# A change to a kernel

A Trainium2 kernel in Tile. Each change is traced through the code before it is run; then its result is given, and at the end why.

## The inputs

From the reference program:

~~~python
D_MODEL = 2048
BATCH = 1
SEQ = 256
DEPTH = 1
DEC_BATCH = 8
DEC_SEQ = 16
PAST_LEN = 128
CHUNK = 64
D_POOL = D_MODEL
POOL_WINDOWS = (2, 4, 8, 16)
N_POOL_GROUPS = len(POOL_WINDOWS)
POOL_GROUP = D_POOL // N_POOL_GROUPS
POOL_KEEP = max(POOL_WINDOWS) - 1
D_INNER = 2 * D_MODEL
SSD_HEAD_DIM = 64
SSD_HEADS = D_INNER // SSD_HEAD_DIM
SSD_GROUPS = 8
HEADS_PER_GROUP = SSD_HEADS // SSD_GROUPS
D_STATE = 128
CONV_W = 4
D_CONV = D_INNER + 2 * SSD_GROUPS * D_STATE
SSD_CHUNK = CHUNK
NORM_GROUP = D_INNER // SSD_GROUPS
D_FF = 4 * D_MODEL
N_BRANCH = 2
OFF_POOL = 0
OFF_Z = OFF_POOL + D_POOL
OFF_XBC = OFF_Z + D_INNER
OFF_DT = OFF_XBC + D_CONV
OFF_GATE = OFF_DT + SSD_HEADS
IN_COLS = OFF_GATE + N_BRANCH * D_MODEL
EPS = 1e-6
kernel_name = 'hybrid_pool_ssd_stream_step'
_drawn_inputs = setup_inputs
def setup_inputs(seed: int = 0) -> dict:
    key = jax.random.key(seed)
    ks = jax.random.split(key, 24)
    f32 = jnp.float32
    nrm = lambda k, shape, s: jax.random.normal(k, shape, f32) * s
    dt0 = jnp.exp(jax.random.uniform(ks[9], (DEPTH, SSD_HEADS), f32, math.log(1e-3), math.log(1e-1)))
    return {
        'x_prompt': nrm(ks[0], (BATCH, SEQ, D_MODEL), 1.0),
        'x_sample': nrm(ks[1], (DEC_BATCH, DEC_SEQ, D_MODEL), 1.0),
        'state_pool': nrm(ks[2], (DEPTH, DEC_BATCH, POOL_KEEP, D_POOL), 1.0),
        'state_conv': nrm(ks[3], (DEPTH, DEC_BATCH, CONV_W - 1, D_CONV), 1.0),
        'state_ssm': nrm(ks[4], (DEPTH, DEC_BATCH, SSD_HEADS, SSD_HEAD_DIM, D_STATE), 0.1),
        'w_in': nrm(ks[5], (DEPTH, D_MODEL, IN_COLS), D_MODEL ** -0.5),
        'pool_w': nrm(ks[6], (DEPTH, N_POOL_GROUPS, POOL_GROUP, POOL_GROUP), POOL_GROUP ** -0.5),
        'pool_scale': 1.0 + nrm(ks[7], (DEPTH, D_POOL), 0.1),
        'conv_w': nrm(ks[8], (DEPTH, CONV_W, D_CONV), CONV_W ** -0.5),
        'conv_b': nrm(ks[10], (DEPTH, D_CONV), 0.01),
        'dt_bias': dt0 + jnp.log(-jnp.expm1(-dt0)),
        'a_log': jnp.log(jax.random.uniform(ks[11], (DEPTH, SSD_HEADS), f32, 1.0, 16.0)),
        'd_skip': 1.0 + nrm(ks[12], (DEPTH, SSD_HEADS), 0.1),
        'ssd_norm': 1.0 + nrm(ks[13], (DEPTH, D_INNER), 0.1),
        'w_pool_proj': nrm(ks[14], (DEPTH, D_POOL, D_MODEL), D_POOL ** -0.5),
        'w_ssd_proj': nrm(ks[15], (DEPTH, D_INNER, D_MODEL), D_INNER ** -0.5),
        'w_out': nrm(ks[16], (DEPTH, D_MODEL, D_MODEL), D_MODEL ** -0.5),
        'g_mix_pre': 1.0 + nrm(ks[17], (DEPTH, D_MODEL), 0.1),
        'g_mix_post': 1.0 + nrm(ks[18], (DEPTH, D_MODEL), 0.1),
        'w_up': nrm(ks[19], (DEPTH, D_MODEL, D_FF), D_MODEL ** -0.5),
        'w_down': nrm(ks[20], (DEPTH, D_FF, D_MODEL), D_FF ** -0.5),
        'g_mlp_pre': 1.0 + nrm(ks[21], (DEPTH, D_MODEL), 0.1),
        'g_mlp_post': 1.0 + nrm(ks[22], (DEPTH, D_MODEL), 0.1),
    }
def setup_inputs(seed=0):
    import zlib
    import numpy as np
    out = dict(_drawn_inputs(seed))
    spreads = {}
    factors = {'conv_b': 3.425}
    for name, (base, spread) in spreads.items():
        noise = np.random.default_rng([zlib.crc32(name.encode()), seed]).standard_normal(out[name].shape)
        drawn = base * np.exp(spread * noise) if base else spread * noise
        out[name] = __import__('jax').numpy.asarray(drawn.astype(out[name].dtype))
    for name, factor in factors.items():
        out[name] = (out[name] * factor).astype(out[name].dtype)
    return out
~~~

## The kernel

This version passes the check below. Parts that the changes do not touch are left out, as marked.

~~~python
from contextlib import ExitStack, nullcontext
import concourse.bass as bass
import concourse.tile as tile
from concourse import mybir
F32 = mybir.dt.float32
F32R = mybir.dt.float32r
I32 = mybir.dt.int32
AF = mybir.ActivationFunctionType
ALU = mybir.AluOpType
PSUM = bass.MemoryType.PSUM
DRAM = bass.MemoryType.DRAM
P = 128
T = 384
TP = 256
NB = 8
TS_ = 16
DM = 2048
KD = DM // P
# ... lines 19 to 24 left out
C_IDENT, C_ONES, C_MASK, C_CM, C_BM = 0, 128, 256, 768, 1024
C_RC, C_SCAN, C_END = 1032, 1096, 1504
V_GPRE, V_GMLP, V_PSC, V_CW, V_CB, V_NRM, V_DSK, V_DTB, V_ALOG, V_END = 0, 16, 32, 48, 240, 288, 320, 352, 353, 384
def build(ctx, tc, io):
    nc = tc.nc
    v, s, te, gp, sy = nc.vector, nc.scalar, nc.tensor, nc.gpsimd, nc.sync
    consts = ctx.enter_context(tc.tile_pool(name="consts", bufs=1))
    wpool = ctx.enter_context(tc.tile_pool(name="wpool", bufs=3))
    psm = ctx.enter_context(tc.tile_pool(name="psm", bufs=2, space=PSUM))
    pss = ctx.enter_context(tc.tile_pool(name="pss", bufs=6, space=PSUM))
    dram = ctx.enter_context(tc.tile_pool(name="dram", bufs=1, space=DRAM))
    cst = consts.tile([P, C_END], F32, name="cst")
    onesr = consts.tile([P, P], F32R, name="onesr")
    vec = consts.tile([P, V_END], F32, name="vec")
    ident = cst[:, C_IDENT : C_IDENT + P]
    ones = cst[:, C_ONES : C_ONES + P]
    def mmtile(name):
        return psm.tile([P, 512], F32, tag="mm", name=name)
    def sstile(name):
        return pss.tile([P, 512], F32, tag="ss", name=name)
    def behind(ins):
        return nullcontext() if ins is None else tc.issue_after(ins.ins)
    def wfetch(src, name):
        w = wpool.tile([P, 1024], F32, tag="w", name=f"w_{name}")
        sy.dma_start(w, src)
        return w, name
    def wsplit(f):
        w, name = f
        h = wpool.tile([P, 1024], F32R, tag="wh", name=f"wh_{name}")
        l = wpool.tile([P, 1024], F32R, tag="wl", name=f"wl_{name}")
        s.activation(h, w, AF.Copy)
        v.tensor_tensor(l, w, h.bitcast(F32), ALU.subtract)
# ... lines 57 to 66 stand in the diff
    def half(o, q, wl_, rhs):
        h, l = wl_
        with behind(last[0] if chain[0] else None):
            for k in range(8):
                i = q * 8 + k
                c = slice(k * P, k * P + P)
                ins = mm3(o, h[:, c], l[:, c], rhs[i][0], rhs[i][1], i == 0, i == len(rhs) - 1)
        last[0] = ins
    queue, ready = [], []
    def take(src, name):
        if not queue and not ready:
            return wload(src, name)
        while queue and len(ready) < 3:
            ready.append((queue[0][1], wload(*queue.pop(0))))
        got, hl = ready.pop(0)
        assert got == name, (got, name)
        return hl
    def proj(units, rhs, name):
        o = bank[0](f"pj_{name}")[:, :T]
# ... lines 86 to 92 stand in the diff
            t = slice(b * P, b * P + P)
            c = slice(k2 * 512, k2 * 512 + 512)
            mh, ml = lhs[k][0][:, t], lhs[k][1][:, t]
            te.matmul(o[b], mh, wh[:, c], start=k == 0, stop=False)
            te.matmul(o[b], mh, wl[:, c], start=False, stop=False)
            last[0] = te.matmul(o[b], ml, wh[:, c], start=False, stop=k == nk - 1)
        for kp in range(n - tail):
            wh, wl = take(*units[kp])
            with behind(last[0] if chain[0] else None):
                for k2 in range(2):
                    for b in range(3):
                        mm(b, wh, wl, kp * 2 + k2, k2)
            if hook and kp in hook:
                hook[kp]()
        w = [wload(*units[kp]) for kp in range(n - tail, n - own)]
        for kp in range(n - own, n):
            f, name = wfetch(*units[kp])
            h = pool.tile([P, 1024], F32R, name=f"eh_{name}")
            l = pool.tile([P, 1024], F32R, name=f"el_{name}")
            s.activation(h, f, AF.Copy)
            v.tensor_tensor(l, f, h.bitcast(F32), ALU.subtract)
# ... lines 114 to 121 stand in the diff
    def newton(y, a, hm):
        v.tensor_scalar(y.bitcast(I32), hm.bitcast(I32), -0.5, MAGIC - 2.0**22 - 2.0**30, ALU.mult, ALU.add)
        for _ in range(3):
            v.tensor_tensor(a, y, y, ALU.mult)
            v.tensor_tensor(a, a, hm, ALU.mult)
            v.scalar_tensor_tensor(out=y, in0=a, scalar=1.5, in1=y, op0=ALU.add, op1=ALU.mult)
        return y
    def norm_bc(pool, sumsq, n, name, after=None):
        h = pool.tile([P, T], F32R, tag="nr", name=f"nh_{name}", bufs=2)
        l = pool.tile([P, T], F32R, tag="nr", name=f"nl_{name}", bufs=2)
        s.activation(h, sumsq, AF.Copy)
        v.tensor_tensor(l, sumsq, h.bitcast(F32), ALU.subtract)
        o = sstile(f"bc_{name}")[:, :T]
        with behind(after):
            te.matmul(o, onesr, h, start=True, stop=False)
            te.matmul(o, onesr, l, start=False, stop=True)
        hm = sumsq
        v.tensor_scalar(hm, o, -0.5 / n, -0.5 * EPS, ALU.mult, ALU.add)
        a = pool.tile([P, T], F32, tag="nr", name=f"na_{name}", bufs=2)
        y = pool.tile([P, T], F32, tag="nr", name=f"ny_{name}", bufs=2)
        return newton(y, a, hm)
# ... lines 143 to 149 left out
    win = io["w_in"]
# ... lines 151 to 153 left out
    small = main.enter_context(tc.tile_pool(name="small", bufs=1, side="right"))
    xgp = main.enter_context(tc.tile_pool(name="xgp", bufs=1, side="right"))
# ... lines 156 to 159 left out
    pa = pha.enter_context(tc.tile_pool(name="pha", bufs=2, reuse_waits="tile"))
# ... lines 161 to 163 left out
    wt = sstile("warm_o")
    for _ in range(NWARM):
        te.matmul(wt, warm[:, :P], warm, start=True, stop=True)
    x0 = pa.tile([P, KD + T], F32, name="x0g", bufs=1)
    sy.dma_start(x0, io["x0g"])
    xr.append(x0[:, KD:])
    eu, xs3 = {}, []
    def eload(k, n):
        w = wpool.tile([P, 1024], F32, tag="w", name=f"w_e{k}")[:, : n * T]
        sy.dma_start(w.rearrange("p (k n) -> p k n", k=n), io["w_e"][k : k + n].rearrange("k p n -> p k n"))
        eu[k] = w, n
    def xload(k):
        x = pa.tile([P, T], F32, name=f"x{k}", bufs=1)
        sy.dma_start(x, io["xT"][k])
        xr.append(x)
    def tload(b):
        x = pa.tile([P, DM], F32, name=f"xt{b}", bufs=1)
        sy.dma_start(x, io["x_tok"][b])
        xs3.append(x)
# ... lines 183 to 185 left out
    for k in range(2, KD, 2):
# ... lines 187 to 191 left out
    f0 = wfetch(in_units(4)[0], "p3_0")
    sy.dma_start(ident, io["cst"][:, C_IDENT : C_IDENT + P])
    tload(2)
    f1 = wfetch(in_units(4)[1], "p3_1")
    sy.dma_start(cst[:, P:], io["cst"][:, P:])
    sy.dma_start(vec, io["vec"])
    def xsplit(k):
# ... lines 199 to 201 left out
        g1 = x0[:, k : k + 1]
        s.activation(h, x, AF.Copy, scale=g1)
        v.scalar_tensor_tensor(out=l, in0=x, scalar=g1, in1=h.bitcast(F32), op0=ALU.mult, op1=ALU.subtract)
        xg.append((h, l))
    early = [sstile(f"pj_p{n}")[:, :T] for n in range(3)]
    turn = [None]
    def esplit(k):
        w, n = eu[k]
        h = wpool.tile([P, 1024], F32R, tag="wh", name=f"wh_e{k}")[:, : n * T]
        l = wpool.tile([P, 1024], F32R, tag="wl", name=f"wl_e{k}")[:, : n * T]
        if k == 0:
            v.tensor_copy(h, w)
        else:
            turn[0] = s.activation(h, w, AF.Copy)
        v.tensor_tensor(l, w, h.bitcast(F32), ALU.subtract)
        return h, l
    def eprod(k, j, hl):
        h, l = hl
        col = lambda n: slice(j * T + n * P, j * T + n * P + P)
        xh, xl = xg[k]
        if k == 0:
            for a, b in ((h, xh), (h, xl), (l, xh)):
                for n in range(3):
                    te.matmul(early[n], a[:, col(n)], b, start=a is h and b is xh, stop=False)
            return
        for n in range(3):
            last[0] = mm3(early[n], h[:, col(n)], l[:, col(n)], xh, xl, False, k == KD - 1)
    sx, hx, ax = (pa.tile([P, 3], F32, name=f"{n}x", bufs=1) for n in ("s", "h", "a"))
    def square(b, ins):
        with behind(ins):
            s.activation(xs3[b], xs3[b], AF.Square, accum_out=sx[:, b : b + 1])
# ... lines 233 to 236 left out
    for k in range(2, KD, 2):
# ... lines 238 to 242 left out
        if k in (10, 14):
            square((k - 10) // 4, turn[0])
    ps3 = sstile("pj_p3")[:, :T]
    early.append(ps3)
    half(ps3, 0, wsplit(f0), xg)
    square(2, None)
    half(ps3, 1, wsplit(f1), xg)
    dgh = pa.tile([P, 3, P], F32R, name="dgh", bufs=1)
    dgl = pa.tile([P, 3, P], F32R, name="dgl", bufs=1)
    v.tensor_scalar(hx, sx, -0.5 / DM, -0.5 * EPS, ALU.mult, ALU.add)
    newton(yx, ax, hx)
    for b in range(3):
        y1 = yx[:, b : b + 1]
        v.tensor_scalar(dgh[:, b, :], ident, y1, None, ALU.mult)
        v.scalar_tensor_tensor(
            out=dgl[:, b, :], in0=ident, scalar=y1, in1=dgh[:, b, :].bitcast(F32), op0=ALU.mult, op1=ALU.subtract
        )
    bc = sstile("bc_x")[:, :T]
    te.matmul(bc, onesr, dgh.rearrange("p b t -> p (b t)"), start=True, stop=False)
    te.matmul(bc, onesr, dgl.rearrange("p b t -> p (b t)"), start=False, stop=True)
# ... lines 263 to 266 left out
    with tc.tile_pool(name="phc", bufs=1, reuse_waits="tile") as pc, tc.tile_pool(name="phc2", bufs=2, reuse_waits="tile") as pc2:
        pst = pc.tile([P, KD, NB, 15], F32, name="pst")
        gp.dma_start(pst, io["state_pool"])
        bufs = []
        for i in range(2):
            b = pc.tile([P, 640], F32, name=f"pbuf{i}")[:, :519]
            gp.memset(b[:, :15], 0.0)
            bufs.append(b)
        A = [
            (pc.tile([P, T], F32R, name=f"ah{n}"), pc.tile([P, T], F32R, name=f"al{n}")) for n in range(KD)
        ]
        dd = [[None] * 4 for _ in range(4)]
        def pool_tile(gi, k4):
# ... lines 280 to 285 left out
            v.tensor_tensor(pv, ps[:, :TP], rstd[:, :TP], ALU.mult)
            v.tensor_tensor(
                sv[:, :, 15:],
                ps[:, TP:].rearrange("p (b t) -> p b t", b=NB),
                rstd[:, TP:].rearrange("p (b t) -> p b t", b=NB),
# ... lines 291 to 296 left out
            gp.dma_start(io["new_pool"][k], stg)
            cur, sh = bf, 1
            while sh < w:
                nx = pc2.tile([P, 519], F32, tag="win", name=f"win{k}_{sh}")
                lo = 2 * sh - 1
                v.tensor_tensor(nx[:, lo:], cur[:, lo:], cur[:, lo - sh : 519 - sh], ALU.add)
                cur, sh = nx, sh * 2
            d = pc2.tile([P, T], F32, tag="d", name=f"d{k}")
            v.scalar_tensor_tensor(
                out=d[:, :TP], in0=cur[:, 15:271], scalar=1.0 / w, in1=pv, op0=ALU.mult, op1=ALU.subtract
            )
            v.scalar_tensor_tensor(
                out=d[:, TP:].rearrange("p (b t) -> p b t", b=NB),
# ... lines 310 to 313 left out
                op1=ALU.subtract,
# ... lines 315 to 317 left out
            v.tensor_tensor(d[:, :16], d[:, :16], pv[:, :16], ALU.subtract)
            h = pc.tile([P, T], F32R, tag=f"dh{k4}", name=f"dh{k}", bufs=1)
            l = pc.tile([P, T], F32R, tag=f"dl{k4}", name=f"dl{k}", bufs=1)
            s.activation(h, d, AF.Copy)
            v.tensor_tensor(l, d, h.bitcast(F32), ALU.subtract)
            dd[gi][k4] = (h, l)
        def pool_map(gi, after=None):
            for hf in range(2):
                h, l = wload(io["pool_w"][gi, hf], f"pw{gi}_{hf}")
                for n2 in range(2):
                    n = gi * 4 + hf * 2 + n2
                    o = sstile(f"pw{n}")[:, :T]
                    with behind(after):
                        for k in range(4):
                            c = slice((n2 * 4 + k) * P, (n2 * 4 + k + 1) * P)
                            mm3(o, h[:, c], l[:, c], dd[gi][k][0], dd[gi][k][1], k == 0, k == 3)
                    ah, al = A[n]
                    sc = vec[:, V_PSC + n : V_PSC + n + 1]
# ... lines 336 to 339 left out
        def gate_a(nb):
            o = three(f"pj_ga{nb}")
            sg = pc2.tile([P, 3, 512], F32, tag="sg", name=f"sg{nb}", bufs=1)
            def done(b):
# ... lines 344 to 346 left out
        def pool_out(nb, sg):
            o = three(f"pj_pp{nb}")
            def done(b):
# ... lines 350 to 352 left out
        def dt_phase(pb):
# ... lines 354 to 356 left out
                hl = wpool.tile([P, 8, 2, NH], F32R, tag="wh", name=f"wh_dt{q}")
# ... lines 358 to 398 left out
            last = cs[:, :, TS_ - 1 : TS_]
# ... lines 400 to 412 left out
        def dt_turn(srcs):
            for r in range(2):
                part = srcs[r * 8 : r * 8 + 8]
# ... lines 416 to 430 left out
        for nb in range(4):
# ... lines 432 to 436 left out
    def gate_b(nb, pool, tag, hook=None):
# ... lines 438 to 440 left out
        def done(b):
# ... lines 442 to 444 left out
    with tc.tile_pool(name="phd", bufs=2, reuse_waits="tile") as pd, tc.tile_pool(
        name="phd1", bufs=1, reuse_waits="tile"
    ) as pd1:
# ... lines 448 to 455 left out
        for i in range(2):
            bst.append(pd1.tile([P, 4, P], F32R, name=f"bst{i}"))
# ... lines 458 to 479 left out
        def conv(ui, c, tag, nb):
            return taps(conv_in(ui, c), c, tag, nb)
# ... lines 482 to 527 left out
        def t_yT(S):
            S.Ys = []
            for q in range(2):
                Y = sstile(f"Y{S.nm}_{q}")
                i = te.transpose(Y[:, TP:T], S.yis[:, q], ident)
                S.Ys.append(Y)
            return i
        def t_Y(S):
            for q, Y in enumerate(S.Ys):
                for sb, e0, c0, n in ((0, 0, 0, TP), (1, TP, P, P), (2, T, TP, P)):
                    for c in range(4):
                        i = te.matmul(
# ... lines 540 to 544 left out
                            skip_group_check=True,
                        )
            return i
        def t_pp(S, py):
            S.pp = py[:, :256]
            for q in range(2):
                for b in range(2):
                    for c in range(4):
                        c4 = slice(c * 32, c * 32 + 32)
                        i = te.matmul(
# ... lines 555 to 561 left out
        def bside(D):
            D.Bk = pd.tile([P, 2, P], F32, tag="Bk", name=f"Bk{D.g}")
            s.copy(D.Bk.rearrange("p b n -> p (b n)"), D.tr[:, :TP])
            Bhl = pd.tile([P, 2, P], F32R, tag="Bhl", name=f"Bhl{D.g}", bufs=1)
            s.activation(Bhl[:, 0, :], D.tr[:, TP:T], AF.Copy)
            v.tensor_tensor(Bhl[:, 1, :], D.tr[:, TP:T], Bhl[:, 0, :].bitcast(F32), ALU.subtract)
# ... lines 568 to 576 left out
        def cside(D):
            D.Cm = pd.tile([P, 2, P], F32, tag="Cm", name=f"Cm{D.g}")
            v.tensor_tensor(
                D.Cm,
                D.CT[:, TP:].unsqueeze(1).to_broadcast([P, 2, P]),
# ... lines 582 to 587 left out
        def xside(S):
# ... lines 589 to 606 left out
            s.activation(xhl[:, 0], S.xdw[:, :, 2, :], AF.Copy)
            v.tensor_tensor(xhl[:, 1], S.xdw[:, :, 2, :], xhl[:, 0].bitcast(F32), ALU.subtract)
# ... lines 609 to 617 left out
        def eside(S, q):
            if q == 0:
                S.E = pd.tile([P, 4, 512], F32, tag="E", name=f"E{S.nm}", bufs=1)
            for hh in (q * 2, q * 2 + 1):
                ch = S.cbcs[q][:, hh % 2]
                s.activation(S.E[:, hh, P:TP], ch[:, P:TP], AF.Exp, bias=tok[:, 9, S.h0 + hh : S.h0 + hh + 1])
                for b, e0 in enumerate((0, TP, T)):
                    s.activation(
# ... lines 626 to 629 left out
                        scale=-1.0,
                    )
            Eq = S.E[:, q * 2 : q * 2 + 2]
            s.activation(Eq[:, :, :P], Eq[:, :, :P], AF.Exp, scale=-1.0)
            s.activation(Eq[:, :, TP:], Eq[:, :, TP:], AF.Exp, scale=-1.0)
# ... lines 635 to 642 left out
        def state(S):
            def t_su():
                hs = S.hs.rearrange("p (r h) n -> p h r n", h=2)
                for r2 in (0, 2):
                    su = [sstile(f"su{S.nm}_{r2}_{h}") for h in range(2)]
                    for r in range(2):
                        for h in range(2):
                            t = slice(h * 64, h * 64 + 64)
                            i = te.matmul(
# ... lines 652 to 657 left out
                    for h in range(2):
                        hr = hs[:, h, r2 : r2 + 2]
                        v.tensor_tensor(hr, hr, su[h].rearrange("p (r n) -> p r n", r=2), ALU.add)
                return i
            lump(t_su)
            gp.dma_start(io["new_ssm_s"][S.qd], S.hs)
        def final(S):
# ... lines 665 to 668 left out
            gp.dma_start(io["new_ssm_p"][i0 : i0 + 2].rearrange("j p n -> p j n"), pe)
            if S.jp == 0:
                D.ssum = pd.tile([P, T], F32, tag="ssum", name=f"ssum{g}", bufs=1)
            for q, j in enumerate(S.js):
                x, z = D.xs[j], D.zs[j]
                v.scalar_tensor_tensor(
                    out=x,
                    in0=x,
                    scalar=vec[:, V_DSK + g * 4 + j : V_DSK + g * 4 + j + 1],
                    in1=S.Ys[q][:, :T],
                    op0=ALU.mult,
                    op1=ALU.add,
                )
                v.tensor_tensor(z, z, x, ALU.mult)
                if j == 0:
                    s.activation(D.ssum, z, AF.Square)
                else:
                    qs = pd.tile([P, T], F32, tag="ysq", name=f"ysq{g}_{j}", bufs=1)
                    s.activation(qs, z, AF.Square)
                    gp.tensor_tensor(D.ssum, D.ssum, qs, ALU.add)
        def finish(D):
            bc = norm_bc(pd, D.ssum, 512, f"g{D.g}", last[0])
            for j in range(4):
                i = D.g * 4 + j
                z = D.zs[j]
                v.scalar_tensor_tensor(
                    out=z, in0=z, scalar=vec[:, V_NRM + i : V_NRM + i + 1], in1=bc, op0=ALU.mult, op1=ALU.mult
                )
                gp.dma_start(a_scr[i], z)
        def pair(D, jp):
            S = Pair()
            S.D, S.g, S.jp, S.js = D, D.g, jp, (jp * 2, jp * 2 + 1)
            S.nm, S.qd = f"{D.g}_{jp}", D.g * 2 + jp
# ... lines 702 to 704 left out
        for g in range(G):
            cs = [32 + g, 40 + g] + [g * 4 + j for j in range(4)]
            names = [f"x{c}" for c in cs] + [f"z{g}_{j}" for j in range(4)]
            queue.extend((in_units(17 + g * 10 + i)[q], f"{nm}_{q}") for i, nm in enumerate(names) for q in range(2))
        queue.extend((io["w_gb"][nb, kp], f"gb{nb}_{kp}") for nb in range(4) for kp in range(8))
        prev = None
        for g in range(G + 1):
            if g == G:
                eside(prev.p[1], 0)
                eside(prev.p[1], 1)
                dside(prev.p[1])
                gate_b(0, pd, "hs")
                py = mmtile("pp_last")
                lump(lambda: t_yT(prev.p[1]))
                lump(lambda: t_Y(prev.p[1]))
                lump(lambda: t_pp(prev.p[1], py))
                state(prev.p[1])
                final(prev.p[1])
                gate_b(1, pd, "hs")
                finish(prev)
                break
            u0 = 17 + g * 10
            D = Pair()
            D.g = g
            D.p = [pair(D, jp) for jp in range(2)]
            D.xs, D.zs = [], []
            D.BT = conv(u0, 32 + g, "BT", 2)
            pload(D.p[0])
            if g:
                eside(prev.p[1], 0)
# ... lines 735 to 742 stand in the diff
            b2 = conv_in(u0 + 4, g * 4 + 2)
            S = D.p[0]
            lump(lambda: t_trx(S))
            lump(lambda: t_cb(D))
            lump(lambda: t_trB(D))
            bside(D)
            if g:
                lump(lambda: t_yT(prev.p[1]))
                lump(lambda: t_Y(prev.p[1]))
            S.py = mmtile(f"py{S.nm}")
            lump(lambda: t_yi(S))
            if g:
                lump(lambda: t_pp(prev.p[1], S.py))
            xside(S)
            mside(D)
            if g:
                state(prev.p[1])
                final(prev.p[1])
            D.xs.append(taps(b2, g * 4 + 2, "xs", 6))
            D.xs.append(conv(u0 + 5, g * 4 + 3, "xs", 6))
            eside(S, 0)
            def zproj(j):
                ps = proj(in_units(u0 + 6 + j), xg, f"z{g}_{j}")
                z = pd.tile([P, T], F32, tag="zs", name=f"zs{g}_{j}", bufs=7)
                v.tensor_tensor(z, ps, rstd, ALU.mult)
# ... lines 768 to 780 stand in the diff
            lump(lambda: t_trx(S1))
            lump(lambda: t_yT(S))
            lump(lambda: t_Y(S))
            S1.py = mmtile(f"py{S1.nm}")
            lump(lambda: t_yi(S1))
            lump(lambda: t_pp(S, S1.py))
            xside(S1)
            state(S)
            final(S)
            prev = D
        gp.dma_start(io["new_conv"], cst_)
    ms_, mtok = [], [None]
    def merge():
        for i in range(4):
            n = len(ms_)
            t = (mmtile if i < 2 else sstile)(f"tr_m{n}")[:, :T]
            with behind(last[0]):
                for b in range(3):
                    last[0] = te.transpose(t[:, b * P : b * P + P], mtok[0][:, b, i * P : i * P + P], ident)
            h = mp.tile([P, T], F32R, name=f"mh{n}")
            l = mp.tile([P, T], F32R, name=f"ml{n}")
            s.activation(h, t, AF.Copy)
            v.tensor_tensor(l, t, h.bitcast(F32), ALU.subtract)
            ms_.append((h, l))
        if len(ms_) == KD:
            mp.tile([P, 120], F32, name="pad_m")
    mpool = ExitStack()
    with ExitStack() as phe:
        pe1 = phe.enter_context(tc.tile_pool(name="phe", bufs=1, reuse_waits="tile"))
        pe2 = phe.enter_context(tc.tile_pool(name="phe2", bufs=3, reuse_waits="tile"))
        pe4 = phe.enter_context(tc.tile_pool(name="phe4", bufs=1, reuse_waits="tile"))
        ab = []
        def aload():
            for i in (len(ab), len(ab) + 1):
# ... lines 815 to 818 left out
                s.activation(h, a, AF.Copy)
                v.tensor_tensor(l, a, h.bitcast(F32), ALU.subtract)
                ab.append((h, l))
        for nb in (2, 3):
            gate_b(nb, pe4, "gbt", {kp: aload for kp in range(8)})
        chain[0] = False
        main.close()
        mp = mpool.enter_context(tc.tile_pool(name="mp", bufs=1, side="right", reuse_waits="tile"))
        for nb in range(4):
            ma = mp.tile([P, 3, 512], F32, tag="mar", name=f"mar{nb}", bufs=1)
            gb = pe4.tile([P, 1536], F32, tag="gbt", name=f"gbr{nb}").rearrange("p (b n) -> p b n", b=3)
            sy.dma_start(ma, ma_scr[nb])
            sy.dma_start(gb, gb_scr[nb])
            o = three(f"pj_sp{nb}")
            def done(b):
                v.tensor_tensor(gb[:, b], o[b], gb[:, b], ALU.mult)
                v.tensor_tensor(ma[:, b], ma[:, b], gb[:, b], ALU.add)
            moving(o, [(io["w_ssd"][nb, kp], f"sp{nb}_{kp}") for kp in range(16)], ab, 0, done, hook={3: merge} if nb else None)
            mtok[0] = ma
# ... lines 838 to 844 stand in the diff
        v.tensor_tensor(pre, pre, st[:, b, 2:3], ALU.add)
        v.tensor_scalar(pre, pre, 1.0 / DM, EPS, ALU.mult, ALU.add)
        root[0] = s.activation(rt, st[:, b, 3:4], AF.Sqrt, bias=pre, scale=1.0 / DM)
        v.tensor_scalar(ms, st[:, b, 3:4], 1.0 / DM, pre, ALU.mult, ALU.add)
# ... lines 849 to 855 stand in the diff
        return y
# ... lines 857 to 862 stand in the diff
        hm = pf.tile([P, 3, DM], F32, name="hm")
        st = pf.tile([P, 3, 4], F32, name="st1")
        st2 = pf.tile([P, 3, 4], F32, name="st2")
# ... lines 866 to 899 stand in the diff
                ms_,
                5 if nb == 3 else 0,
                done,
# ... lines 903 to 1013 stand in the diff
            for b in range(3):
                y = postnorm(pf2, st2, b, "n2")
                v.tensor_scalar(dgh[:, b, :], ident, y, None, ALU.mult)
                v.scalar_tensor_tensor(
# ... lines 1018 to 1024 stand in the diff
            last[0] = te.matmul(bc, onesr, dgl.rearrange("p b t -> p (b t)"), start=False, stop=True)
        with behind(last[0]):
            half(ups[2], 1, wload(io["w_up"][2, 1], "up2_1"), xs2)
        s.copy(r2, bc)
    mpool.close()
    with tc.tile_pool(name="phg", bufs=1, reuse_waits="tile") as pg, tc.tile_pool(
        name="phg2", bufs=2, reuse_waits="tile"
    ) as pg2:
        hacc = pg.tile([P, 3, DM], F32, name="hacc")
        gpo = pg.tile([P, DM], F32, name="gpo2")
        gp.dma_start(gpo, io["g_mlp_post"].partition_broadcast(P))
        s.activation(gpo, gpo, AF.Copy, scale=-0.5)
        st3 = pg.tile([P, 3, 4], F32, name="st3")
        pg.tile([P, 112], F32, name="pad_e")
        NC = 8
        for c8 in range(NC):
            hh = []
            for f8 in range(8):
                f = c8 * 8 + f8
                ps = ups[f] if f < 3 else proj([io["w_up"][f, 0], io["w_up"][f, 1]], xs2, f"up{f}")
                t = pg2.tile([P, T], F32, tag="t", name=f"ht{f}")
                v.scalar_tensor_tensor(out=t, in0=ps, scalar=0.0, in1=r2, op0=ALU.max, op1=ALU.mult)
                s.activation(t, t, AF.Square)
                h = pg2.tile([P, T], F32R, tag=f"hh{f8}", name=f"hh{f}", bufs=1)
                l = pg2.tile([P, T], F32R, tag=f"hl{f8}", name=f"hl{f}", bufs=1)
                s.activation(h, t, AF.Copy)
                v.tensor_tensor(l, t, h.bitcast(F32), ALU.subtract)
                hh.append((h, l))
            for nb in range(4):
                o = [sstile(f"wd{c8}_{nb}_{b}") for b in range(3)]
                def done(b):
                    dst = hacc[:, b, blk(nb)]
# ... lines 1057 to 1059 left out
                    v.tensor_tensor(dst, o[b], dst, ALU.add)
                    if c8 < NC - 1:
                        return
                    q = pg2.tile([P, 512], F32, tag="q3", name=f"q3_{nb}_{b}")
                    s.activation(q, dst, AF.Square, accum_out=st3[:, b, nb : nb + 1])
                    if nb < 3:
                        v.tensor_tensor(dst, dst, gpo[:, blk(nb)], ALU.mult)
# ... lines 1067 to 1070 left out
                    v.tensor_tensor(z3, dst, gpo[:, blk(nb)], ALU.mult)
                    y = postnorm(pg2, st3, b, "n3", doubled=True)
                    for i in range(4):
                        z = z3 if i == 3 else hacc[:, b, blk(i)]
                        v.scalar_tensor_tensor(
                            out=z, in0=z, scalar=y, in1=x1[:, b, blk(i)], op0=ALU.mult, op1=ALU.add
                        )
                        sy.dma_start(io["y"][b][:, blk(i)], z)
                moving(
                    o,
                    [(io["w_down"][c8, nb, kp], f"wd{c8}_{nb}_{kp}") for kp in range(4)],
                    hh,
                    4 if c8 == NC - 1 and nb == 3 else 0,
                    done,
# ... lines 1085 to 1087 left out
def _consts(np):
# ... lines 1089 to 1107 left out
    m[TP::TS_] = 0.0
# ... lines 1109 to 1116 left out
def kernel(**inputs):
# ... lines 1118 to 1127 left out
    xcat = np.concatenate([a["x_prompt"].reshape(TP, DM), a["x_sample"].reshape(P, DM)])
    chan = lambda x: x.reshape(-1, P).T
    vec = np.zeros((P, V_END), np.float32)
    vec[:, V_GPRE:V_GMLP] = chan(a["g_mix_pre"][0])
    vec[:, V_GMLP:V_PSC] = chan(a["g_mlp_pre"][0])
    vec[:, V_PSC:V_CW] = chan(a["pool_scale"][0])
    vec[:, V_CW:V_CB] = a["conv_w"][0].reshape(4, 48, P).transpose(2, 1, 0).reshape(P, 192)
    vec[:, V_CB:V_NRM] = chan(a["conv_b"][0])
    vec[:, V_NRM:V_DSK] = chan(a["ssd_norm"][0])
    vec[:, V_DSK:V_DTB] = chan(np.repeat(a["d_skip"][0], 64))
    vec[:NH, V_DTB] = a["dt_bias"][0]
    vec[:NH, V_ALOG] = a["a_log"][0]
    d = {
        "cst": _consts(np),
        "vec": vec,
        "xT": np.ascontiguousarray(xcat.T).reshape(KD, P, T),
        "x0g": np.concatenate([chan(a["g_mix_pre"][0]), xcat[:, :P].T], axis=1),
        "w_e": np.ascontiguousarray(w_in[:, :T]).reshape(KD, P, T),
# ... lines 1146 to 1156 left out
        "w_up": _tiles(np, a["w_up"][0], range(0, 4 * DM, P)),
# ... lines 1158 to 1160 left out
        "state_pool": np.ascontiguousarray(a["state_pool"][0].reshape(NB, 15, KD, P).transpose(3, 2, 0, 1)),
# ... lines 1162 to 1170 left out
    outs = {
        "y": (3, P, DM),
        "new_pool": (KD, P, 9, 15),
# ... lines 1174 to 1178 left out
    io = {k: nc.dram_tensor(k, x.shape, F32, kind="ExternalInput").ap() for k, x in d.items()}
    for k, shp in outs.items():
        io[k] = nc.dram_tensor(k, shp, F32, kind="ExternalOutput").ap()
    with tile.TileContext(nc) as tc, ExitStack() as ctx:
        build(ctx, tc, io)
# ... lines 1184 to 1189 left out
    return (
        c(y[:TP].reshape(1, TP, DM)),
        c(y[TP:].reshape(NB, TS_, DM)),
# ... lines 1193 to 1199 left out
~~~

## The check

Each version is built for the chip and then run in the instruction-level simulator with its race detector on. The run must end, and the outputs must be finite and agree with the reference within bounds. A version can fail by a data race, a semaphore race, a deadlock, NaN or inf, wrong values, a read of memory that it has not written, or a refusal by the build. The simulator fills memory that was never written with NaN and refuses most reads of bytes that still belong to an earlier tile. Tile gives a tile its slot at its first write; tiles of one tag take their slots in the order in which the code first writes them, while other ready work may be reordered; a deadlock over slots is found when the kernel is built.

## Change 1, to the kernel above

~~~diff
--- before.py
+++ after.py
@@ -57,10 +57,10 @@
         return h, l
     def wload(src, name):
         return wsplit(wfetch(src, name))
-    def mm3(out, wh, wl, xh, xl, first, last):
-        te.matmul(out, wh, xh, start=first, stop=False)
-        te.matmul(out, wh, xl, start=False, stop=False)
-        return te.matmul(out, wl, xh, start=False, stop=last)
+    def mm3(out, wh, wl, xh, xl, first, last, **how):
+        te.matmul(out, wh, xh, start=first, stop=False, **how)
+        te.matmul(out, wh, xl, start=False, stop=False, **how)
+        return te.matmul(out, wl, xh, start=False, stop=last, **how)
     last = [None]
     bank = [mmtile]
     chain = [False]
@@ -86,7 +86,7 @@
         for q, src in enumerate(units):
             half(o, q, take(src, f"{name}_{q}"), rhs)
         return o
-    def moving(o, units, lhs, tail, done, pool=None, own=0, hook=None):
+    def moving(o, units, lhs, tail, done, pool=None, own=0, hook=None, mid=None):
         nk = 2 * len(units)
         n = len(units)
         def mm(b, wh, wl, k, k2):
@@ -114,8 +114,11 @@
             w.append((h, l))
         for b in range(3):
             for i, (wh, wl) in enumerate(w):
-                for k2 in range(2):
-                    mm(b, wh, wl, (n - tail + i) * 2 + k2, k2)
+                if mid and (b, i) in mid:
+                    mid[b, i]()
+                with behind(last[0] if mid else None):
+                    for k2 in range(2):
+                        mm(b, wh, wl, (n - tail + i) * 2 + k2, k2)
             done(b)
     def three(name):
         return [sstile(f"{name}_{b}") for b in range(3)]
@@ -735,8 +738,9 @@
             D.CT = conv(u0 + 1, 40 + g, "CT", 2)
             if g:
                 eside(prev.p[1], 1)
+            D.xs.append(conv(u0 + 2, g * 4, "xs", 6))
+            if g:
                 dside(prev.p[1])
-            D.xs.append(conv(u0 + 2, g * 4, "xs", 6))
             cload(D.p[0])
             cside(D)
             D.xs.append(conv(u0 + 3, g * 4 + 1, "xs", 6))
@@ -768,13 +772,13 @@
                 s.activation(z, z, AF.Silu)
                 D.zs.append(z)
             zproj(0)
-            if g:
-                finish(prev)
             pload(D.p[1])
             eside(S, 1)
             zproj(1)
+            if g:
+                finish(prev)
+            zproj(2)
             dside(S)
-            zproj(2)
             cload(D.p[1])
             zproj(3)
             S1 = D.p[1]
@@ -838,7 +842,7 @@
     res = ctx.enter_context(tc.tile_pool(name="res", bufs=1, reuse_waits="tile"))
     x1 = res.tile([P, 3, DM], F32, name="x1")
     r2 = res.tile([P, T], F32, name="r2")
-    root = [None]
+    root = [None, None]
     def postnorm(pool, st, b, name, doubled=False):
         pre, ms, rt, y = (pool.tile([P, 1], F32, tag=f"n{i}", name=f"n{i}_{name}{b}", bufs=3) for i in range(4))
         v.tensor_tensor(pre, st[:, b, 0:1], st[:, b, 1:2], ALU.add)
@@ -849,7 +853,7 @@
         v.reciprocal(y, rt)
         v.tensor_scalar(ms, ms, y, y, ALU.mult, ALU.mult)
         if doubled:
-            v.scalar_tensor_tensor(out=y, in0=ms, scalar=3.0, in1=y, op0=ALU.subtract, op1=ALU.mult)
+            root[1] = v.scalar_tensor_tensor(out=y, in0=ms, scalar=3.0, in1=y, op0=ALU.subtract, op1=ALU.mult)
             return y
         v.tensor_scalar(ms, ms, -0.5, 1.5, ALU.mult, ALU.add)
         v.tensor_tensor(y, y, ms, ALU.mult)
@@ -857,6 +861,14 @@
     blk = lambda i: slice(i * 512, i * 512 + 512)
     for b in range(3):
         sy.dma_start(x1[:, b, :], io["x_tok"][b])
+    NE = 4
+    pg0 = ctx.enter_context(tc.tile_pool(name="pg0", bufs=1, reuse_waits="tile"))
+    xs2 = []
+    def xtiles(pool, n):
+        for _ in range(n):
+            k = len(xs2)
+            xs2.append((pool.tile([P, T], F32R, name=f"x1h{k}"), pool.tile([P, T], F32R, name=f"x1l{k}")))
+    xtiles(pg0, NE)
     with tc.tile_pool(name="phf", bufs=1, side="right", reuse_waits="tile") as pf, tc.tile_pool(
         name="phf2", bufs=2, side="right", reuse_waits="tile"
     ) as pf2:
@@ -866,34 +878,91 @@
         phk = ExitStack()
         pk = phk.enter_context(tc.tile_pool(name="phk", bufs=1, reuse_waits="tile"))
         ys = [None] * 3
+        ca, cd = [None], [None]
+        def act(fn):
+            with behind(ca[0]):
+                ca[0] = fn()
+        def dve(fn):
+            with behind(cd[0]):
+                cd[0] = fn()
         def residual(b, i):
             xb = x1[:, b, blk(i)]
-            return v.scalar_tensor_tensor(
-                out=xb, in0=hm[:, b, blk(i)], scalar=ys[b], in1=xb, op0=ALU.mult, op1=ALU.add
+            dve(
+                lambda: v.scalar_tensor_tensor(
+                    out=xb, in0=hm[:, b, blk(i)], scalar=ys[b], in1=xb, op0=ALU.mult, op1=ALU.add
+                )
             )
         def square(b, i):
             q = pf2.tile([P, 512], F32, tag="q", name=f"q2_{b}_{i}", bufs=1)
-            return s.activation(q, x1[:, b, blk(i)], AF.Square, accum_out=st2[:, b, i : i + 1])
+            act(lambda: s.activation(q, x1[:, b, blk(i)], AF.Square, accum_out=st2[:, b, i : i + 1]))
+        A, L = [], []
+        def turn(o, blocks, ks):
+            with behind(last[0]):
+                j = 0
+                for k in ks:
+                    for b in blocks:
+                        i = te.transpose(o[:, j * P : j * P + P], x1[:, b, k * P : k * P + P], ident)
+                        j += 1
+            last[0] = i
+        def early_turn():
+            j = len(A)
+            A.append(sstile(f"trm{j}"))
+            turn(A[j], (0, 1), (2 * j, 2 * j + 1))
+        def late_turn():
+            i = len(L)
+            L.append(sstile(f"trl{i}"))
+            turn(L[i], (2,), range(4 * i, 4 * i + 4))
+        def part(k, late):
+            i = k % 4 if late else k % 2
+            o = L[k // 4] if late else A[k // 2]
+            t = slice(TP, T) if late else slice(0, TP)
+            n = P if late else TP
+            g1 = vec[:, V_GMLP + k : V_GMLP + k + 1]
+            return o[:, i * n : i * n + n], xs2[k][0][:, t], xs2[k][1][:, t], g1
+        def hi(ks, late):
+            for k in ks:
+                src, h, l, g1 = part(k, late)
+                act(lambda: s.activation(h, src, AF.Copy, scale=g1))
+        def lo(ks, late):
+            for k in ks:
+                src, h, l, g1 = part(k, late)
+                dve(
+                    lambda: v.scalar_tensor_tensor(
+                        out=l, in0=src, scalar=g1, in1=h.bitcast(F32), op0=ALU.mult, op1=ALU.subtract
+                    )
+                )
+        def first_turns():
+            early_turn()
+            early_turn()
+            hi(range(4), False)
+            lo(range(4), False)
         for nb in range(4):
-            gpo = pf2.tile([P, 512], F32, tag="gpo", name=f"gpo{nb}")
+            gpo = pf2.tile([P, 512], F32, tag="gpo", name=f"gpo{nb}", bufs=1)
             sy.dma_start(gpo, io["g_mix_post"][blk(nb)].partition_broadcast(P))
             s.activation(gpo, gpo, AF.Copy, scale=-0.5)
             o = [sstile(f"wo{nb}_{b}") for b in range(3)]
+            def scaled(b, nb, o, gpo):
+                return v.tensor_tensor(hm[:, b, blk(nb)], o[b], gpo, ALU.mult)
             def done(b):
                 q = pf2.tile([P, 512], F32, tag="q", name=f"q1_{nb}_{b}", bufs=1)
-                s.activation(q, o[b], AF.Square, accum_out=st[:, b, nb : nb + 1])
-                v.tensor_tensor(hm[:, b, blk(nb)], o[b], gpo, ALU.mult)
+                sq = lambda: s.activation(q, o[b], AF.Square, accum_out=st[:, b, nb : nb + 1])
                 if nb < 3:
+                    sq()
+                    scaled(b, nb, o, gpo)
                     return
-                ys[b] = postnorm(pf2, st, b, "n1", doubled=True)
+                act(sq)
+                with behind(ca[0]), behind(cd[0]):
+                    ys[b] = postnorm(pf2, st, b, "n1", doubled=True)
+                ca[0], cd[0] = root[0], root[1]
                 if b == 2:
                     return
-                for i in range(4):
+                for i in range(3):
                     residual(b, i)
+                dve(lambda: scaled(b, nb, o, gpo))
+                residual(b, 3)
                 if b == 1:
-                    with behind(root[0]):
-                        for i in range(4):
-                            square(0, i)
+                    square(0, 0)
+                    square(0, 1)
             moving(
                 o,
                 [(io["w_out"][nb, kp], f"wo{nb}_{kp}") for kp in range(8)],
@@ -903,111 +972,89 @@
                 pk,
                 5 if nb == 3 else 0,
                 None if nb else {3: merge},
+                {(2, 3): first_turns} if nb == 3 else None,
             )
-            lastwo = last[0]
         phk.close()
         pga = ctx.enter_context(tc.tile_pool(name="pga", bufs=1, reuse_waits="tile"))
-        xs2 = [
-            (pga.tile([P, T], F32R, name=f"x1h{k}"), pga.tile([P, T], F32R, name=f"x1l{k}")) for k in range(KD)
-        ]
+        xtiles(pga, KD - NE)
         ups = [mmtile(f"pj_up{n}")[:, :T] for n in range(2)]
-        uw = {n: wload(io["w_up"][n, q], f"up{n}_{q}") for n, q in ((0, 0), (1, 0))}
-        uw[2] = wload(io["w_up"][0, 1], "up0_1")
+        uw = [wload(io["w_up"][n, q], f"up{n}_{q}") for n, q in ((0, 0), (1, 0), (0, 1))]
         chain[0] = True
-        last[0] = lastwo
-        rt2 = root[0]
-        def turn(o, blocks, ks):
-            def go():
-                j = 0
-                for k in ks:
-                    for b in blocks:
-                        i = te.transpose(o[:, j * P : j * P + P], x1[:, b, k * P : k * P + P], ident)
-                        j += 1
-                return i
-            with behind(last[0]):
-                last[0] = go()
-        ca, cd = [rt2], [None]
-        def act(fn):
-            with behind(ca[0]):
-                ca[0] = fn()
-        def dve(fn):
-            with behind(cd[0]):
-                cd[0] = fn()
-        def part(k, late):
-            i = k % 4 if late else k % 2
-            o = L[k // 4] if late else A[k // 2]
-            t = slice(TP, T) if late else slice(0, TP)
-            n = P if late else TP
-            g1 = vec[:, V_GMLP + k : V_GMLP + k + 1]
-            return o[:, i * n : i * n + n], xs2[k][0][:, t], xs2[k][1][:, t], g1
-        def hi(k, late):
-            src, h, l, g1 = part(k, late)
-            act(lambda: s.activation(h, src, AF.Copy, scale=g1))
-        def lo(k, late):
-            src, h, l, g1 = part(k, late)
-            dve(
-                lambda: v.scalar_tensor_tensor(
-                    out=l, in0=src, scalar=g1, in1=h.bitcast(F32), op0=ALU.mult, op1=ALU.subtract
-                )
-            )
-        def early_turn(j):
-            o = sstile(f"trm{j}")
-            turn(o, (0, 1), (2 * j, 2 * j + 1))
-            return o
-        def late_turn(i):
-            o = sstile(f"trl{i}")
-            turn(o, (2,), range(4 * i, 4 * i + 4))
-            return o
-        def prod(n, ks, w):
+        front, back = slice(0, TP), slice(TP, T)
+        def prod(ns, ks, t=slice(0, T)):
             with behind(last[0]):
                 for k in ks:
-                    c = slice(k % 8 * P, k % 8 * P + P)
-                    ins = mm3(ups[n], w[0][:, c], w[1][:, c], xs2[k][0], xs2[k][1], k == 0, k == KD - 1)
+                    for n in ns:
+                        w = uw[n + k // 8 * 2]
+                        c = slice(k % 8 * P, k % 8 * P + P)
+                        ins = mm3(
+                            ups[n][:, t],
+                            w[0][:, c],
+                            w[1][:, c],
+                            xs2[k][0][:, t],
+                            xs2[k][1][:, t],
+                            k == 0 and t is not back,
+                            k == KD - 1,
+                            skip_group_check=True,
+                        )
             last[0] = ins
-        A, L = [early_turn(j) for j in range(5)], []
-        dve(lambda: residual(2, 0))
-        L.append(late_turn(0))
-        for g in range(4):
-            ks = range(4 * g, 4 * g + 4)
-            for k in ks:
-                hi(k, False)
-            if g:
-                act(lambda: square(1, g - 1))
-            for pair in ((ks[:2], ks[2:]) if g == 0 else (ks,)):
-                for k in pair:
-                    lo(k, False)
-                for k in pair:
-                    hi(k, True)
-                for k in pair:
-                    lo(k, True)
-            if g < 3:
-                dve(lambda: residual(2, g + 1))
-            def more():
-                A.append(early_turn(5 + g))
-                L.append(late_turn(g + 1))
-            if g == 0:
-                for k in ks:
-                    for n in range(2):
-                        prod(n, (k,), uw[n])
-                    if k == 2:
-                        more()
-            elif g == 1:
-                for k in (4, 5):
-                    for n in range(2):
-                        prod(n, (k,), uw[n])
-                more()
-                prod(0, (6, 7), uw[0])
-                prod(1, (6, 7), uw[1])
-                uw[3] = wload(io["w_up"][1, 1], "up1_1")
-            else:
-                for k in ks:
-                    prod(0, (k,), uw[2])
-                    if k == 10:
-                        more()
-        prod(1, range(8, KD), uw[3])
+        def chained(src, name):
+            w, _ = wfetch(src, name)
+            h = wpool.tile([P, 1024], F32R, tag="wh", name=f"wh_{name}")
+            l = wpool.tile([P, 1024], F32R, tag="wl", name=f"wl_{name}")
+            act(lambda: s.activation(h, w, AF.Copy))
+            dve(lambda: v.tensor_tensor(l, w, h.bitcast(F32), ALU.subtract))
+            return h, l
+        early_turn()
+        early_turn()
+        residual(2, 0)
+        hi((4, 5, 6, 7), False)
+        lo((4, 5), False)
+        prod((0, 1), range(4), front)
+        dve(lambda: scaled(2, 3, o, gpo))
+        late_turn()
+        square(0, 2)
+        hi(range(4), True)
+        prod((0, 1), (4, 5), front)
+        lo(range(4), True)
+        residual(2, 1)
+        lo((6, 7), False)
+        residual(2, 2)
+        residual(2, 3)
+        prod((0, 1), range(4), back)
+        square(0, 3)
+        early_turn()
+        late_turn()
+        square(1, 0)
+        square(1, 1)
+        prod((0, 1), (6, 7), front)
+        hi((8, 9), False)
+        hi(range(4, 8), True)
+        lo((8, 9), False)
+        lo(range(4, 8), True)
+        early_turn()
+        late_turn()
+        prod((0, 1), range(4, 8), back)
+        for ks in ((10, 11),):
+            hi(ks, False)
+            lo(ks, False)
+        hi(range(8, 12), True)
+        lo(range(8, 12), True)
+        early_turn()
+        early_turn()
+        late_turn()
+        prod((0,), range(8, 12))
+        hi(range(12, 16), False)
+        lo(range(12, 16), False)
+        hi(range(12, 16), True)
+        lo(range(12, 16), True)
+        prod((0,), range(12, 16))
+        uw.append(chained(io["w_up"][1, 1], "up1_1"))
+        prod((1,), range(8, KD))
         chain[0] = False
-        for b, i in ((1, 3), (2, 0), (2, 1), (2, 2), (2, 3)):
-            act(lambda: square(b, i))
+        for b, i in ((1, 2), (1, 3), (2, 0), (2, 1), (2, 2), (2, 3)):
+            square(b, i)
+        u20 = chained(io["w_up"][2, 0], "up2_0")
         dgh = pf.tile([P, 3, P], F32R, name="dgh2")
         dgl = pf.tile([P, 3, P], F32R, name="dgl2")
         with behind(cd[0]):
@@ -1018,7 +1065,7 @@
                     out=dgl[:, b, :], in0=ident, scalar=y, in1=dgh[:, b, :].bitcast(F32), op0=ALU.mult, op1=ALU.subtract
                 )
         ups.append(sstile("pj_up2")[:, :T])
-        half(ups[2], 0, wload(io["w_up"][2, 0], "up2_0"), xs2)
+        half(ups[2], 0, u20, xs2)
         bc = sstile("bc2")[:, :T]
         with behind(last[0]):
             te.matmul(bc, onesr, dgh.rearrange("p b t -> p (b t)"), start=True, stop=False)
~~~

### Trace

1. Hunks in order.
 - `mm3` gains `**how`, passed to its three matmuls.
 - `moving` gains `mid`. In the tail it runs `mid[b, i]()` and puts each pair of `mm` behind `last[0]`.
 - Group loop: `conv(u0 + 2, g * 4, "xs", 6)` moves before `dside(prev.p[1])`. `finish(prev)` moves after `zproj(1)`, and `zproj(2)` before `dside(S)` (tags `xs`, `zs`).
 - `root` gets two entries, and `postnorm` stores its last vector instruction in `root[1]`.
 - New left pool `pg0` holds `xs2[0..3]`.
 - The w_out phase gets chains `ca`/`cd`, helpers moved up, `gpo` with `bufs=1`, a late `scaled`, and `first_turns`.
 - The up-projection front is rewritten: `pga` holds 12 pairs, `prod` has column ranges, and `chained` loads are added.
 - `half(ups[2], 0, u20, xs2)`.

2. `mm3`. Old callers pass no keywords, so they are unchanged. Only `prod` passes `skip_group_check=True`, a keyword the kernel already gives to a matmul in `t_Y`.

3. `moving`. For nb=3 the call gives tail=5, own=5, n=8. The main loop covers kp 0..2, `w` holds five pairs, and (2, 3) is a real position. For nb<3, `w` is empty and `mid` is None. The turns run between i=2 and i=3 of b=2 while `o[2]` is an open group. Does a transpose disturb it? By the Trainium skill's PSUM page, bits are cleared per bank, and trm0/trm1 are separate `sstile` banks. `mm` for kp 6 then keeps start=False on `o[2]`. Closed.

4. Group loop, `zs` with bufs=7. Before `finish(prev)` the live tiles are the four in `prev.zs` plus new z0 and z1, six in all. z2 is written after `finish` in the code and would be the seventh, which still fits. `prev.zs` is read by `final(prev.p[1])` earlier. `D.ssum` has bufs=1. The new group's first write is in `final(S)`, after `finish(prev)`. Closed.

5. `xs` with bufs=6. At the moved conv the live tiles are at most prev.xs[2], prev.xs[3] and the new one. `dside` is left out. Nothing printed makes the conv depend on it, and `t_Y(prev.p[1])` still comes after it.

6. `root[1]` is set only in the `doubled` branch. Its reader `ca[0], cd[0] = root[0], root[1]` follows a `doubled=True` call. At b=0 `cd[0]` is None, and `behind(None)` is `nullcontext`. Closed.

7. Space at the w_out peak, in bytes per partition.
 - consts: 6016+512+1536 = 8064.
 - wpool: 3·3·4096 = 36864.
 - res: 24576+1536 = 26112.
 - pg0: 8·1536 = 12288.
 - pk: 10·4096 = 40960.
 - mp: 32·1536+6144+480 = 55776.
 - pf: 24576+96+3072 = 27744.
 - pf2: 2048+2048+12 small tiles at 32 = 4480.

 The sum is 212288. The Trainium skill's SBUF page gives 224−16 = 208 KiB = 212992, so 704 remain. Rounding st and st2 to 64 each costs 32 more. A second `gpo` buffer would overflow, and `bufs=1` removes it. Lines 143 to 149 are left out and could hold a tile, which is unknown. After `phk.close()`, pg0+pga = 12288+36864 = 49152, the old size, so the later phase does not grow.

8. `gpo` with `bufs=1`. The load for nb+1 waits for the three `scaled` of nb, which need only earlier matmuls and no later DMA. `gpo3` is last read by `scaled(2, 3, o, gpo)` and no gpo4 follows. At that call `o` and `gpo` are still nb=3's, since `turn` and `part` use their own local `o`.

9. Values in `done` at nb=3. For b=0 and 1, residual 0..2 read hm blocks written at nb 0..2, then `scaled` writes block 3, then `residual(b, 3)`. For b=2, `residual(2, 0)` comes first, then `scaled(2, 3, ...)`, then residual 1, 2, 3. No hm block is read before it is written. The sum of squares comes from `o[b]`, not hm, so the late `scaled` does not alter `ys[2]`.

10. Turns. `first_turns` reads x1 blocks 0 and 1, columns 0..511, after `done(0)` and `done(1)`. Early turns total 2+2+1+1+2 = 8, so A[0..7]. Late turns number four. Late turn 0 reads block 2 columns 0..511 after `residual(2, 0)`. Late turns 1..3 follow `residual(2, 3)`. Layout: an early turn stores k-major, 256 per k, and `part` reads `i * 256` with i=k%2. A late turn stores 128 per k with i=k%4. They match. First uses are hi(4..7)→A[2], A[3]; hi(8,9)→A[4]; hi(10,11)→A[5]; hi(12..15)→A[6], A[7]; hi(4..7, True)→L[1]; hi(8..11, True)→L[2]; and the last→L[3]. Each is made earlier.

11. Split accumulation. Does `back` at k=0 without start add onto stale data? `prod((0, 1), range(4), front)` comes first and issues start=True at k=0 on each `ups[n]`. The skill's PSUM page says this clears bits over the whole 2 KiB bank in the written quadrants, and all 128 partitions are written. Columns 256..383 have clear bits, so the first back matmul overwrites and the next two add. For k 8..15 the full width accumulates in both parts. Coverage for n=0 and 1: front 0-3, 4-5, 6-7; back 0-3, 4-7; full 8-15. Each k occurs once per column range. The stop is at k=15. Neither `early_turn` nor `late_turn` uses the `mm` banks. Closed.

12. Reads of `xs2` before writes. Front 0-3 follows `lo(range(4), False)`, and back 0-3 follows `lo(range(4), True)`. Front 4,5 follows lo(4,5), and front 6,7 follows lo((6, 7), False). Back 4-7 follows lo(4..8, True). Full 8-11 follows lo 8-9, lo 10-11 and lo(8..12, True), and 12-15 likewise. Every column range is written in code before it is read.

13. Weights. The index `n + k // 8 * 2` gives 0=up0_0, 1=up1_0, 2=up0_1, 3=up1_1. Entry 3 is appended before `prod((1,), range(8, KD))`. With three slots, up1_1 needs up0_0 or its equal released, whose last reader is back 4-7. u20 takes up1_0's slot with the same last reader. up2_1 needs up0_1, last read by prod((0,), 12-15). All precede in the PE chain.

14. Could the three chains and six `ss` banks form a cycle?
 - PE: T0, T1, the rest of b=2, T2, T3, front 0-3, late0, front 4,5, back 0-3, T4, late1, front 6,7, T5, late2, back 4-7.
 - trm3 needs one wo3 bank free, and wo3_0's readers `sq` and `scaled(0)` are earlier. late0 can take wo3_1's. T4 can take trm0's, freed by lo(0,1).
 - ACT `sq` for b=2 sits after hi(0..3), which needs only T0 and T1, issued before the end of b=2.
 - DVE `lo(range(4), True)` needs late0, which needs residual(2,0), earlier on DVE.

 Every edge points back in code order, so no cycle forms.

15. `q` with bufs=1 is written only by ACT: q1_3_1, q2_0_0, q2_0_1, q1_3_2, the same order as the `ca` chain. The st2 squares are (0,0),(0,1),(0,2),(0,3),(1,0),(1,1) and then six in the loop, 12 in all, before `postnorm(pf2, st2, ...)`. `n3` has bufs=3. ys[0..2] are last read by residuals that precede the n2 tiles. Closed.

16. Overlay. `pga` lies over `pk`. Its first writes, hi(4..7), follow the `sq` of b=2, which waits for the last reads of the `eh`/`el` tiles. Operands stay legal: PE writes PSUM, ACT and DVE read one PSUM tensor each, and no GpSimd instruction is added on PSUM.

17. Weighing. No fault was found. The riskiest new access is the back half of `ups[n]` accumulated without its own start, closed by `k == 0 and t is not back` with front issued first. The remaining doubt is the 704-byte space margin and the left-out lines. The forecast is that the version passes.

Verdict before the run: it passes the check (chance of passing: 87 in 100).

### Result

The version passed the check.

## Why change 1 passed

A near version was refused by the build:

~~~text
ValueError: Not enough space for pool "phk" with 40 kb per partition, max_allocated=0 in MemoryType.SB. There was 32.5 kb per partition left
  Pool allocated at kernel.py:879
  line 1231, in kernel: with tile.TileContext(nc) as tc, ExitStack() as ctx:
~~~

From that version to this one:

~~~diff
--- before.py
+++ after.py
@@ -862,5 +862,5 @@
     for b in range(3):
         sy.dma_start(x1[:, b, :], io["x_tok"][b])
-    NE = 6
+    NE = 4
     pg0 = ctx.enter_context(tc.tile_pool(name="pg0", bufs=1, reuse_waits="tile"))
     xs2 = []
@@ -937,10 +937,6 @@
             hi(range(4), False)
             lo(range(4), False)
-        def more_turns():
-            early_turn()
-            hi((4, 5), False)
-            lo((4, 5), False)
         for nb in range(4):
-            gpo = pf2.tile([P, 512], F32, tag="gpo", name=f"gpo{nb}")
+            gpo = pf2.tile([P, 512], F32, tag="gpo", name=f"gpo{nb}", bufs=1)
             sy.dma_start(gpo, io["g_mix_post"][blk(nb)].partition_broadcast(P))
             s.activation(gpo, gpo, AF.Copy, scale=-0.5)
@@ -977,5 +973,5 @@
                 5 if nb == 3 else 0,
                 None if nb else {3: merge},
-                {(2, 3): first_turns, (2, 4): more_turns} if nb == 3 else None,
+                {(2, 3): first_turns} if nb == 3 else None,
             )
         phk.close()
@@ -985,4 +981,5 @@
         uw = [wload(io["w_up"][n, q], f"up{n}_{q}") for n, q in ((0, 0), (1, 0), (0, 1))]
         chain[0] = True
+        front, back = slice(0, TP), slice(TP, T)
         def prod(ns, ks, t=slice(0, T)):
             with behind(last[0]):
@@ -997,10 +994,9 @@
                             xs2[k][0][:, t],
                             xs2[k][1][:, t],
-                            k == 0,
+                            k == 0 and t is not back,
                             k == KD - 1,
                             skip_group_check=True,
                         )
             last[0] = ins
-        front, back = slice(0, TP), slice(TP, T)
         def chained(src, name):
             w, _ = wfetch(src, name)
@@ -1011,19 +1007,21 @@
             return h, l
         early_turn()
+        early_turn()
         residual(2, 0)
-        residual(2, 1)
-        hi((6, 7), False)
-        lo((6, 7), False)
+        hi((4, 5, 6, 7), False)
+        lo((4, 5), False)
         prod((0, 1), range(4), front)
         dve(lambda: scaled(2, 3, o, gpo))
         late_turn()
         square(0, 2)
-        square(0, 3)
         hi(range(4), True)
         prod((0, 1), (4, 5), front)
         lo(range(4), True)
+        residual(2, 1)
+        lo((6, 7), False)
         residual(2, 2)
         residual(2, 3)
         prod((0, 1), range(4), back)
+        square(0, 3)
         early_turn()
         late_turn()
~~~

The tightest place is SBUF while `phk` is open beside `pg0`, `mp`, `phf` and `phf2`. The near version had `NE = 6` and two `gpo` buffers. The build refused it: "Not enough space for pool "phk" with 40 kb per partition", with 32.5 kb left, so 7.5 kb short.

Going to `NE = 4` drops two pairs of [P, T] tiles: 4·1536 = 6144 bytes. `bufs=1` on `gpo` drops one [P, 512] tile: 2048 bytes. Together that is 8 KiB, so 40.5 kb is left against 40 kb, about 0.5 kb spare. Neither edit alone is enough: 38.5 kb or 34.5 kb. The deciding rule is the builder's space check, stated by the message. The skill's SBUF page gives the limit of about 208 KiB.

The near version also passed `k == 0` as start for the back columns. The skill's PSUM page says such a start clears the written-bits of the whole bank. The later front products of k = 6, 7 would then overwrite the front sums of k = 0 to 5. `k == 0 and t is not back` prevents this. The build stopped first, so that fault was not run.

On a chip. No chip run of this version is shown, and a pass in the simulator leaves that open.

The trace in hindsight. The forecast was right. Step 7 decided space and step 11 the split accumulation. Step 7's printed tiles do add to 212288, but "so 704 remain" (672 after its rounding) is too high: the message gives 32.5 + 8 − 40 = 0.5 kb, about 512 bytes. The other 160 or so are not explained by the printed tiles. Step 7 rested on left-out lines 143 to 149; the build's acceptance settles that doubt. Its statement that a second `gpo` buffer would overflow holds: 2048 exceeds either figure. Step 5 left `dside` unseen; the pass settles it for the simulator only.

To carry over. When a change holds new tiles across a phase that is already nearly full, add every open pool in bytes against the limit. When an accumulation is split by columns within one bank and the parts are interleaved, check that only the first matmul there starts it.
